# A change to a kernel

A Trainium2 kernel in Tile. Each change is traced through the code before it is run; then its result is given, and at the end why.

## The inputs

From the reference program:

~~~python
D_MODEL = 1024
BATCH = 1
SEQ = 1024
DEPTH = 1
HEAD_DIM = 64
HEADS_PER_GROUP = 4
DILATED_GROUPS = ((128, 1), (512, 4), (2048, 16))
N_ATTN_GROUPS = len(DILATED_GROUPS)
N_ATTN_HEADS = N_ATTN_GROUPS * HEADS_PER_GROUP
ATTN_WIDTH = N_ATTN_HEADS * HEAD_DIM
ATTN_OUT_WIDTH = HEADS_PER_GROUP * HEAD_DIM
BLOCK = 128
N_BUCKETS = 32
MAX_DISTANCE = 2048
NEG_INF = -1e30
SSM_GROUP = 16
SSM_WIDTH = 512
SSM_GROUPS = SSM_WIDTH // SSM_GROUP
SSM_STATE = 64
DT_MIN = 1e-3
DT_MAX = 1e-1
D_FF = 2816
EPS = 1e-6
IN_WIDTH = 3 * ATTN_WIDTH + SSM_WIDTH + 2 * D_MODEL
kernel_name = "hybrid_dilated_attn_s5_macaron"
~~~

The reference program's inputs, by name, type and shape:

~~~text
x: float32 [1, 1024, 1024]
ffn1_norm: float32 [1, 1024]
ffn1_w_gate: float32 [1, 1024, 2816]
ffn1_w_up: float32 [1, 1024, 2816]
ffn1_w_down: float32 [1, 2816, 1024]
mix_norm: float32 [1, 1024]
w_in: float32 [1, 1024, 4864]
gate_bias: float32 [1, 2048]
rel_bias_table: float32 [32, 12]
ssm_a_re: float32 [1, 32, 64]
ssm_a_im: float32 [1, 32, 64]
ssm_log_dt: float32 [1, 32]
ssm_b_re: float32 [1, 32, 64, 16]
ssm_b_im: float32 [1, 32, 64, 16]
ssm_c_re: float32 [1, 32, 16, 64]
ssm_c_im: float32 [1, 32, 16, 64]
ssm_d: float32 [1, 512]
ssm_w_glu: float32 [1, 512, 1024]
w_attn_branch: float32 [1, 256, 1024]
w_ssm_branch: float32 [1, 512, 1024]
w_out: float32 [1, 1024, 1024]
ffn2_norm: float32 [1, 1024]
ffn2_w_gate: float32 [1, 1024, 2816]
ffn2_w_up: float32 [1, 1024, 2816]
ffn2_w_down: float32 [1, 2816, 1024]
final_norm: float32 [1024]
~~~

## The kernel

This version passes the check below. Parts that the changes do not touch are left out, as marked.

~~~python
import math
from contextlib import ExitStack
import numpy as np
import concourse.bass as bass
import concourse.tile as tile
from concourse import mybir
from concourse._compat import with_exitstack
F32 = mybir.dt.float32
F32R = mybir.dt.float32r
I32 = mybir.dt.int32
AF = mybir.ActivationFunctionType
OP = mybir.AluOpType
AX = mybir.AxisListType
S = 1024
D = 1024
KD = 8
NT = 8
FF = 2816
NF = FF // 128
EPS = 1e-6
# ... lines 21 to 28 left out
class _Recorder:
    def __init__(self, engine, ops):
        self._engine, self._ops = engine, ops
    def __getattr__(self, name):
        f = getattr(self._engine, name)
        return lambda *a, **k: self._ops.append(lambda: f(*a, **k))
@with_exitstack
def tile_layer(ctx: ExitStack, tc: tile.TileContext, w, out: bass.AP, taps=None):
    nc = tc.nc
    ctx.enter_context(tc.manual_schedule())
    consts = ctx.enter_context(tc.tile_pool(name="consts", bufs=1))
    sb = ctx.enter_context(tc.tile_pool(name="sb", bufs=1))
    ps = ctx.enter_context(tc.tile_pool(name="ps", bufs=1, space=bass.MemoryType.PSUM))
    dram = ctx.enter_context(tc.tile_pool(name="dram", bufs=1, space=bass.MemoryType.DRAM))
    V, A, G, P = nc.vector, nc.scalar, nc.gpsimd, nc.tensor
    def bank(i):
        return ps.tile([128, 512], F32, name=f"bank{i}", tag=f"bank{i}")
    def slot(name, dt=F32):
        return sb.tile([128, 1024], dt, name=name, tag="g", bufs=41)
    def half_slot(name):
        return sb.tile([128, 512], F32, name=name, tag="h", bufs=15)
    def two(name):
        t = slot(name)
        return t[:, :512], t[:, 512:]
    def dt_(shape, name):
        return dram.tile(list(shape), F32, name=name)
    def split(hi, lo, src, scale=None, e=None):
        if scale is None:
            A.copy(out=hi, in_=src)
            (e or V).tensor_tensor(out=lo, in0=src, in1=hi.bitcast(F32), op=OP.subtract)
        else:
            A.activation(out=hi, in_=src, func=AF.Copy, scale=scale)
            V.scalar_tensor_tensor(lo, src, scale, hi.bitcast(F32), op0=OP.mult, op1=OP.subtract)
    pid = half_slot("pid")[:, :128]
    G.iota(pid, pattern=[[1, 128]], base=0, channel_multiplier=-1, allow_small_or_imprecise_dtypes=True)
    ident = consts.tile([128, 128], F32, name="ident")
    V.tensor_scalar(ident, pid, 0.0, None, op0=OP.is_equal)
    gains = consts.tile([128, 3, KD], F32, name="gains")
    gbias = consts.tile([128, 16], F32, name="gbias")
    loads, makes = [], []
    st = {"load": 0, "pre": 0, "make": 0, "use": 0, "ahead": 4, "rb": 4, "pre_ahead": 2}
    raws, units = {}, {}
    def load_to(n):
        while st["load"] < min(n, len(loads)):
            raws[st["load"]] = loads[st["load"]]()
            st["load"] += 1
    def pump(to):
        to = min(to, len(makes))
        while st["make"] < to:
            while st["pre"] < min(st["make"] + st["pre_ahead"], len(makes)):
                need, pre = makes[st["pre"]][:2]
                load_to(need)
                if pre:
                    pre()
                st["pre"] += 1
            units[st["make"]] = makes[st["make"]][2]()
            st["make"] += 1
            nx = makes[min(st["make"], len(makes) - 1)]
            load_to(nx[0] + min(st["rb"], nx[3]))
    def next_unit(ahead=None):
        n = st["use"]
        st["use"] += 1
        pump(n + 1 + (st["ahead"] if ahead is None else ahead))
        return units.pop(n)
    def pair(name):
        t = slot(name, F32R)
        return t[:, :512], t[:, 512:]
    def plain(dma):
        i = len(loads)
# ... lines 98 to 101 left out
        def make():
            hi, lo = slot("whi", F32R), slot("wlo", F32R)
            split(hi, lo, raws.pop(i), None, G)
            return hi, lo
        loads.append(load)
        makes.append((i + 1, None, make, 9))
    def small(src):
        i = len(loads)
        def load():
            r = half_slot("araw")
            nc.sync.dma_start(out=r, in_=src)
            return r
        def make():
            p = pair("ap")
            split(p[0], p[1], raws.pop(i))
            return p
        loads.append(load)
        makes.append((i + 1, None, make, 9))
# ... lines 120 to 123 left out
    def mm3(pt, lhs, rhs, start, stop, more=False):
        P.matmul(pt, lhsT=lhs[0], rhs=rhs[0], start=start, stop=False, skip_group_check=more)
        P.matmul(pt, lhsT=lhs[0], rhs=rhs[1], start=False, stop=False, skip_group_check=more)
        P.matmul(pt, lhsT=lhs[1], rhs=rhs[0], start=False, stop=stop, skip_group_check=more)
    HALF = (slice(0, 512), slice(512, 1024))
    def proj(pt, u, rhs, off=0, step=128, k0=0, k1=None):
        n = len(rhs)
        for k in range(k0, n if k1 is None else k1):
            kk = slice(off + step * k, off + step * k + 128)
            mm3(pt, (u[0][:, kk], u[1][:, kk]), rhs[k], k == 0, k == n - 1)
# ... lines 134 to 140 stand in the diff
        if dve:
            V.tensor_tensor_reduce(o, x, x, 1.0, 0.0, OP.mult, OP.add, acc)
        else:
            A.activation(out=o, in_=x, func=AF.Square, accum_out=acc)
        if i == 3:
            (V if t > 3 else G).tensor_scalar(acc, acc, 1.0 / D, EPS, op0=OP.mult, op1=OP.add)
# ... lines 147 to 152 stand in the diff
            E.tensor_scalar(m, r, r, z, op0=OP.mult, op1=OP.mult)
            E.tensor_scalar(r, m, 1.5, r, op0=OP.add, op1=OP.mult)
    pend = []
    def settle(left=0):
        while len(pend) > left:
            pend.pop(0)()
    def norm_to(t):
        h, i = divmod(t, 4)
        V.tensor_scalar(XN[t], X[t], SS[h][:, 1, i:i + 1], None, op0=OP.mult)
    def rstd_first(h, i0, i1, E):
        y, r, m, _, z = (SS[h][:, i, i0:i1] for i in range(5))
        E.tensor_scalar(y, y, 1.0 / D, EPS, op0=OP.mult, op1=OP.add)
        E.tensor_scalar(z, y, -0.5, None, op0=OP.mult)
        E.tensor_scalar(r.bitcast(I32), y.bitcast(I32), -0.5, float(0x5F3759DF), op0=OP.mult, op1=OP.add)
        for _ in range(3):
            E.tensor_tensor(out=m, in0=r, in1=r, op=OP.mult)
            E.tensor_tensor(out=m, in0=m, in1=z, op=OP.mult)
            if E is V:
                E.scalar_tensor_tensor(r, m, 1.5, r, op0=OP.add, op1=OP.mult)
            else:
                E.tensor_scalar(m, m, 1.5, None, op0=OP.add)
                E.tensor_tensor(out=r, in0=m, in1=r, op=OP.mult)
    def norm_act(t):
        h, i = divmod(t, 4)
        A.activation(out=XN[t], in_=X[t], func=AF.Copy, scale=SS[h][:, 1, i:i + 1])
    def turned(h, k, b):
        pt = bank(b)
        for i in range(4):
            P.transpose(pt[:, i * 128:(i + 1) * 128], XN[4 * h + i][:, k * 128:(k + 1) * 128], ident)
        return pt
    def h_seven(h, gi, banks, H, pts=None):
        def put(name, k, f, e=None):
            p = pair(name)
# ... lines 186 to 206 stand in the diff
                del XN[i]
            return
        t2 = [slot("t2") for _ in range(2)]
# ... lines 210 to 223 stand in the diff
            F["T3", k], F["b22", k] = two("F2")
            p1, p2 = (turned(h, 4 * j + k, banks[(2 * k + j) % len(banks)]) for j in range(2))
# ... lines 226 to 252 stand in the diff
    def seven(ap, c0):
        c = {}
        def load(d2):
            def f():
                r = slot("wraw").rearrange("p (k c) -> p k c", k=4)
                src = ap[512 * d2:512 * d2 + 512, c0:c0 + 256].rearrange("(k p) c -> p k c", p=128)
                nc.sync.dma_start(out=r, in_=src)
                c[f"a1{d2 + 1}"], c[f"a2{d2 + 1}"] = r[:, :, :128], r[:, :, 128:]
                return None
            return f
        def comb(name, a, b, op, into=None):
            def f():
                o = c[into] if into else half_slot(name).rearrange("p (k c) -> p k c", k=4)
                V.tensor_tensor(out=o, in0=c[a], in1=c[b], op=op)
                c[name] = o
            return f
        pre = {"S2": (comb("S1", "a21", "a22", OP.add), comb("S2", "S1", "a11", OP.subtract)),
               "S3": (comb("S3", "a21", "a11", OP.subtract, "a21"),),
               "S4": (comb("S4", "a12", "S2", OP.subtract, "S2"),)}
        def make(name):
            def f():
                p = pair("wp")
                pv = [x.rearrange("p (k c) -> p k c", k=4) for x in p]
                split(pv[0], pv[1], c[name])
                if name == "S1":
                    del c["S1"]
                return p
            return f
        return load(0), load(1), {n: ((lambda fs=pre[n]: [f() for f in fs]) if n in pre else None, make(n))
                                  for n in SEVEN}
    def seven_units(ms):
        i, us = len(loads), ms[:HEADS]
        for d in range(2):
            loads.extend(m[d] for m in us)
        for x, n in enumerate(FIRST):
            makes.extend((i + (j + 1 if x == 0 else len(us) + j + 1),) + m[2][n] + (min(x, 1) * 0,)
                         for j, m in enumerate(us))
        i = len(loads)
# ... lines 291 to 304 stand in the diff
        for k in range(4):
            kk = slice(128 * k, 128 * k + 128)
            mm3(pt, (a[0][:, kk], a[1][:, kk]), b[k], new and k == 0, k == 3, not new)
            if k == 1:
                yield MID
    class Stores(list):
        def extend(self, items):
            list.extend(self, [(2, o, t, None) for o, t in items])
        def add(self, o, t, then=None):
            self.append((2, o, t, then))
        def step(self):
            new = [(n - 1, *r) for n, *r in self]
            self[:] = [x for x in new if x[0] > 0]
            for n, o, t, then in new:
                if n <= 0:
                    nc.sync.dma_start(out=o, in_=t)
                    if then:
                        then()
# ... lines 323 to 332 stand in the diff
                A.activation(out=s1, in_=pt, func=AF.Copy, scale=scale(m))
            return s1
        def plus(m, o, pt, t):
            if scale(m) is None:
# ... lines 337 to 381 stand in the diff
                emit(m, (0, 0), pa, None)
                yield
            py = bank(b2)
            yield from product(py, next_unit(), H["T1"], True)
            used(m, "T1")
            s2 = half_slot("s2")
            plus(m, s2, py, s1)
            yield
            pz = bank(b1)
            yield from product(pz, next_unit(), H["T3"], True)
            used(m, "T3")
            emit(m, (1, 1), pz, s2)
            yield
            yield from product(py, next_unit(), H["b22"], False)
            used(m, "b22")
            emit(m, (0, 1), py, s1)
            yield
            yield from product(pz, next_unit(), H["T4"], False)
# ... lines 400 to 416 stand in the diff
                    A.activation(out=t, in_=pt, func=AF.Silu)
# ... lines 418 to 436 stand in the diff
                    if o == "S1":
                        ab["S1"], ab["S2"] = two("S12")
                    elif o not in ab:
                        ab[o] = half_slot(o)
                    G.tensor_tensor(out=ab[o], in0=ab[a], in1=ab[b], op=op)
                    store(o)
                return f
            def store(*names):
                late.extend((aD[c, LEFT.index(n)], ab[n]) for n in names)
            store((0, 0), (1, 0), (1, 1))
            slow.extend((tt("S1", (0, 1), (1, 1), OP.add), tt("S2", "S1", (0, 0), OP.subtract),
                         tt((0, 1), (0, 0), (0, 1), OP.subtract), tt("S4", (1, 0), "S2", OP.subtract)))
        def each():
# ... lines 450 to 456 stand in the diff
    LEFT = ((0, 0), (1, 0), "S2", "S1", "S4", (0, 1), (1, 1))
    def down_units(d, n, left):
        ev, od, t1 = {}, {}, {}
        def load(x, c, r):
            def f():
                x[c] = slot("wraw")
                nc.sync.dma_start(out=x[c], in_=d[128 * r:128 * r + 128, :])
            return f
        def tt(o, a, b, op):
            return lambda: G.tensor_tensor(out=o(), in0=a(), in1=b(), op=op)
        def t1_(c):
            def f():
                t1[c] = half_slot("T1")
                G.tensor_tensor(out=t1[c], in0=od[c][:, HALF[1]], in1=ev[c][:, HALF[0]], op=OP.subtract)
            return f
        for m in range(7):
            for c in range(n):
# ... lines 474 to 477 left out
                if m < 2:
                    loads.append(load((ev, od)[m], c, 2 * c + m))
                pre = {1: tt(e(1), o(1), e(1), OP.subtract), 2: tt(e(0), e(1), e(0), OP.add), 3: t1_(c),
                       4: tt(e(0), o(0), e(0), OP.subtract)}.get(m)
                raw = (e(0), o(0), e(0), lambda c=c: t1.pop(c), lambda c=c: od.pop(c)[:, HALF[1]], e(1),
                       lambda c=c: ev.pop(c)[:, HALF[0]])[m]
                def make(raw=raw):
                    p = pair("wp")
                    split(p[0], p[1], raw())
                    return p
                makes.append((len(loads), pre, make, 9))
                left(m, c)
    def down(n, src, scale, before, after, flag=None, tail=4):
        U1, U2, U4 = [{} for _ in range(3)]
        pts, late = {}, min(4, n - 1)
# ... lines 493 to 496 left out
        def onto(t, hh, v):
            V.scalar_tensor_tensor(X[t][:, HALF[hh]], v, scale, X[t][:, HALF[hh]], op0=OP.mult, op1=OP.add)
        def prod(m, side, new, tail, fin, first=None):
            U = {}
            def acc(c, i):
                wu, a = U[c]
                if new and c == 0:
                    pts[side, i] = bank(4 * side + i)
                tt = slice(128 * i, 128 * i + 128)
                mm3(pts[side, i], (a[0][:, tt], a[1][:, tt]), wu, new and c == 0, c == n - 1, not new)
            for c in range(n - tail):
                U[c] = next_unit(), next_unit()
                for i in range(4):
                    acc(c, i)
                del U[c]
                if first:
                    first(c)
                yield
            for i in range(4):
                if first:
                    first(n - tail + i)
                for c in range(n - tail, n):
                    if i == 0:
                        U[c] = next_unit(), next_unit()
                    acc(c, i)
                fin(i, pts[side, i])
                yield
        def keep1(i, pt):
            U1[i], U2[i] = two("U")
            A.copy(out=U1[i], in_=pt)
        def keep(U):
            def f(i, pt):
                if i not in U:
                    U[i], U[i + 1] = two("U")
                V.tensor_tensor(out=U[i], in0=pt, in1=U1[i], op=OP.add)
            return f
# ... lines 533 to 535 left out
        def mix0(c):
            if c < 4:
                onto(c, 0, pts.pop((0, c)))
                before(c, 0)
                onto(c, 1, U1.pop(c))
        def x1(c):
            if c == 0:
                load_x_(1)
            if late <= c < late + 4:
                i = c - late
                onto(4 + i, 1, U4.pop(i))
                onto(4 + i, 0, U2.pop(i))
# ... lines 548 to 556 left out
        yield from prod(0, 0, True, 1, keep1)
        yield from prod(1, 0, False, 1, lambda i, pt: None)
        yield from prod(2, 1, True, 1, keep(U2))
        yield from prod(3, 1, False, 1, keep(U4), x0)
        yield from prod(4, 1, False, 4, end0, mix0)
        if flag is not None:
            flag.append(True)
        yield from prod(5, 0, True, 1, lambda i, pt: onto(4 + i, 1, pt), x1)
        yield from prod(6, 0, False, tail, end1, x1_done)
    def when(flag, gen):
        while not flag:
            yield
        yield from gen
    Ed = dt_((12, 128, 384), "Ed")
    def later(n, gen):
        for _ in range(n):
            yield
        yield from gen
    E1 = dt_((12, 384), "E1")
    def bias_tables():
        for g, d in enumerate(DIL):
            tab = consts.tile([4, NB], F32, name=f"tab{g}")
            A.dma_start(out=tab, in_=w["rel_bias_table"][:, 4 * g:4 * g + 4].rearrange("b h -> h b"),
                        allow_slow_non_contiguous=True)
            e = half_slot("e")[:4, :384]
            G.memset(e, NEG)
            s = 0
            while s <= 128:
                b, s1 = _bucket(s * d), s
                while s1 < 128 and _bucket((s1 + 1) * d) == b:
                    s1 += 1
                V.tensor_copy(out=e[:, 255 - s1:256 - s], in_=tab[:, b:b + 1].to_broadcast([4, s1 - s + 1]))
                s = s1 + 1
            yield
            A.dma_start(out=E1[4 * g:4 * g + 4], in_=e)
            del e
            yield
        for _ in range(3):
            yield
        for h in range(12):
            A.dma_start(out=Ed[h], in_=E1[h:h + 1, :].to_broadcast([128, 384]))
            yield
# ... lines 599 to 619 left out
    def s5_base():
# ... lines 621 to 625 left out
        A.dma_start(out=raw[:, 0], in_=w["ssm_a_re"][0].rearrange("(p a) n -> p (a n)", a=2))
        A.dma_start(out=raw[:, 1], in_=w["ssm_a_im"][0].rearrange("(p a) n -> p (a n)", a=2))
        ld = sb.tile([16, 2], F32, name="ld", tag="ld")
        A.dma_start(out=ld, in_=w["ssm_log_dt"][0].rearrange("(p a) -> p a", a=2))
        A.dma_start(out=DC, in_=w["ssm_d"][0].rearrange("(u p) -> p u", p=128), allow_slow_non_contiguous=True)
# ... lines 631 to 637 left out
        pt = bank(7)
# ... lines 639 to 644 left out
        V = _Recorder(nc.vector, ops)
        ct = half_slot("ct")
        def tt(o, a, b, op):
            V.tensor_tensor(out=o, in0=a, in1=b, op=op)
# ... lines 649 to 682 left out
        k, r, r2, s, c, b1 = z[6], z[7], z[8], z[9], z[10], z[11]
# ... lines 684 to 703 left out
        V.tensor_scalar(c, c, 1.0, None, op0=OP.add)
        V.tensor_copy(out=zi[1], in_=k)
        V.tensor_scalar(zi[2], zi[1], 1, None, op0=OP.bitwise_and)
        V.tensor_copy(out=b1, in_=zi[2])
        V.tensor_scalar(zi[2], zi[1], 2, None, op0=OP.bitwise_and)
        ss, sc = z[12], z[13]
        V.tensor_copy(out=ss, in_=zi[2])
        tt(sc, ss, b1, OP.add)
        V.tensor_scalar(ss, ss, -1.0, 1.0, op0=OP.mult, op1=OP.add)
        V.tensor_scalar(z[14], sc, 1.0, None, op0=OP.is_ge)
        V.tensor_scalar(sc, sc, 3.0, None, op0=OP.is_lt)
# ... lines 715 to 724 left out
        are, aim = PW[:, 0, :, 1], PW[:, 1, :, 1]
# ... lines 726 to 738 left out
        V.reciprocal(out=den, in_=den)
# ... lines 740 to 783 left out
        V.tensor_copy(out=AIS[:, 1], in_=AW[:, 1, :, 0])
        V.tensor_reduce(out=DEL, in_=ident.rearrange("p (g c) -> p c g", c=16), axis=AX.X, op=OP.add)
# ... lines 786 to 806 left out
    def s5_tile(ut):
# ... lines 808 to 815 left out
        U = slot("U").rearrange("p (g x) -> p g x", g=8)
# ... lines 817 to 820 left out
        W, CA = two("W"), slot("CA")
# ... lines 822 to 825 left out
        for o, X_, lo, sg in ((W, BB, 0, 1), (CAv, CT, 1, -1)):
# ... lines 827 to 855 left out
        V.tensor_copy(out=ks[:, 144:256], in_=pk[:, 16:128])
# ... lines 857 to 890 left out
        E = m12[:, 256:384].rearrange("p (i q k) -> p i q k", i=2, q=4)
        V.tensor_copy(out=E[:, :, :, 0:15], in_=Vr[:, :, :, 0:15, T5 - 1])
# ... lines 893 to 901 left out
        t2 = half_slot("t2")[:, :480].rearrange("p (q k m) -> p q k m", q=4, k=15)
# ... lines 903 to 915 left out
        pts = (bank(6), bank(7))
# ... lines 917 to 934 left out
    def s5_all():
        for ut in range(4):
            for _ in s5_tile(ut):
                late5.step()
                yield
        while len(saved) < 22:
            yield
        fetch(0, "vqk")
        late5.flush()
        done["s5"] = 4
# ... lines 945 to 956 left out
    def attention():
        I, SS, PP, EX = {}, {}, {}, {}
        def nk(it, b):
            return 256 if (it % 3 == 0 and b > 0) or (it % 3 == 1 and b % 2) else 128
        def scores(it, b):
# ... lines 962 to 967 left out
            pts = [t[:, 256 * (b % 2):256 * (b % 2) + n] for t in I["pts"]]
# ... lines 969 to 988 left out
        def turn(it, b):
# ... lines 990 to 1086 left out
        V.tensor_tensor(out=nat(M, 4), in0=nat(R[0][:, 0], 4), in1=vw(R[1][:, 0], 4), op=OP.max)
        V.tensor_tensor(out=nat(M, 16), in0=nat(M, 16), in1=vw(R[2][:, 0], 16), op=OP.max)
        for g, d in enumerate(DIL):
            V.tensor_tensor(out=nat(Eg[:, g], d), in0=vw(R[g][:, 0], d), in1=nat(M, d), op=OP.subtract)
        A.activation(out=Eg, in_=Eg, func=AF.Exp)
# ... lines 1092 to 1094 left out
        V.tensor_tensor(out=nat(M, 4), in0=nat(R[0][:, 1], 4), in1=vw(R[1][:, 1], 4), op=OP.add)
        V.tensor_tensor(out=nat(M, 16), in0=nat(M, 16), in1=vw(R[2][:, 1], 16), op=OP.add)
        V.reciprocal(out=M, in_=M)
# ... lines 1098 to 1131 left out
        for _ in range(6):
# ... lines 1133 to 1141 left out
    MATS = [("u", 0), ("u", 1)] + [(n, g) for g in range(3) for n in "qkv"] + [("g", i) for i in range(8)]
    saved = set()
    def mixer_units():
        wi = w["w_in"][0]
        ms = [seven(wi, {"q": 0, "k": 768, "v": 1536, "u": 2304, "g": 2816}[n] + 256 * i) for n, i in MATS]
        seven_units(ms)
    def project(H, second_half, freed):
        tiles, late = {}, Stores()
        def emit(m, blk, pt, t):
# ... lines 1151 to 1192 left out
            def f(r):
                rv = r.rearrange("p (k a c) -> p k a c", k=4, a=2)
                for a in range(2):
                    nc.sync.dma_start(out=rv[:, :, a, :], in_=gl.rearrange("(k p) c -> p k c", p=128)
                                      [:, :, 512 * a + 128 * o:512 * a + 128 * o + 128])
# ... lines 1198 to 1205 left out
    MS = {}
    def tanh_half(o, x):
        A.activation(out=o, in_=x, func=AF.Tanh, scale=0.5)
    def gated(o, pt, t):
        V.scalar_tensor_tensor(o, t, 1.0, pt, op0=OP.add, op1=OP.mult)
# ... lines 1211 to 1266 left out
    def out_operands(wo):
        wr = {}
        def load(k):
            def f():
                wr[k] = slot("wraw")
                nc.sync.dma_start(out=wr[k], in_=wo[128 * k:128 * k + 128, :])
            return f
        def left(k, h):
            def make():
                p = pair("ap")
                split(p[0], p[1], raw_m[k // 2].pop((k % 2, h)))
                return p
            makes.append((len(loads), None, make, 9))
        def right(k, hh):
            def make():
                p = pair("wp")
                split(p[0], p[1], wr[k][:, HALF[hh]])
                if hh:
                    del wr[k]
                return p
            makes.append((len(loads), None, make, 9))
        for k in range(KD):
            loads.append(load(k))
# ... lines 1290 to 1292 left out
        for k in range(KD):
            left(k, 1)
    def out_product(src, before, after, flag):
        W, L, pts = {}, {}, {}
# ... lines 1297 to 1300 left out
        def acc(hh, i, k):
            if k == 0:
                pts[hh, i] = bank(4 * hh + i if flag == [] else i)
            tt = slice(128 * i, 128 * i + 128)
            mm3(pts[hh, i], (L[k][0][:, tt], L[k][1][:, tt]), W[k, hh], k == 0, k == KD - 1)
        def done_(t, hh):
            V.tensor_tensor(out=X[t][:, HALF[hh]], in0=pts.pop((hh, t % 4)), in1=X[t][:, HALF[hh]], op=OP.add)
            (after if hh else before)(t, hh)
        tail = 2
        for k in range(KD):
            if k == 1:
                load_x_(0)
            W[k, 0], W[k, 1], L[k] = next_unit(), next_unit(), next_unit()
            if k < KD - tail:
# ... lines 1315 to 1318 left out
                del L[k]
        for i in range(4):
            for hh in range(2):
                for k in range(KD - tail, KD):
# ... lines 1323 to 1325 left out
        L.clear()
        flag.append(True)
        for hh in range(2):
            tail = 4 if hh else 1
            for k in range(KD):
                if hh == 0:
                    L[k] = next_unit(2)
                    if k == 1:
                        load_x_(1)
                if k < KD - tail:
                    for i in range(4):
                        acc(hh, i, k)
                    del W[k, hh]
                    if hh:
                        del L[k]
                        pump(st["make"] + 1)
                    yield
            for i in range(4):
                for k in range(KD - tail, KD):
                    acc(hh, i, k)
                done_(4 + i, hh)
                if hh:
                    pump(st["make"] + 1)
                if hh or i == 3:
                    yield
            for k in range(KD - tail, KD):
                del W[k, hh]
    def attn_out():
# ... lines 1354 to 1359 left out
        for m in range(8):
            if m % 4 == 0:
                wa = next_unit()
# ... lines 1363 to 1365 left out
            ms, gm = MS.pop(m), ga.pop(m)
            for h in range(2):
                pa = bank((2 * m + h) % 4)
                proj(pa, wa, [tuple(x[:, HALF[h]] for x in oT[i]) for i in range(2)], 128 * (m % 4), 512)
                g = raw_m[m // 2][m % 2, h] = gm[:, HALF[h]]
                gated(g, pa, g)
                G.tensor_tensor(out=g, in0=g, in1=ms[:, HALF[h]], op=OP.add)
            yield
    X1, X2 = dt_((8, 128, 1024), "X1"), dt_((8, 128, 1024), "X2")
    def run(main, *side, often=()):
        side = list(side)
        for x in main:
            for s in list(side):
                if (x != MID or s in often) and next(s, "end") == "end":
                    side.remove(s)
        return side
    pace = [2]
    def fast(gen):
        n = 0
        while True:
            n += pace[0]
            while n >= 8:
                n -= 8
                if next(gen, "end") == "end":
                    return
            yield
    def drain(side):
        while side:
            for s in list(side):
                if next(s, "end") == "end":
                    side.remove(s)
# ... lines 1397 to 1400 left out
        for i in range(4):
            X[4 * h + i] = slot("x")
            nc.sync.dma_start(out=X[4 * h + i], in_=xin[4 * h + i])
    load_x(0)
    nc.sync.dma_start(out=gains[:, 0], in_=w["ffn1_norm"][0].rearrange("(k p) -> p k", p=128),
                      allow_slow_non_contiguous=True)
    ffn_units(1)
# ... lines 1408 to 1415 stand in the diff
        gain_in(1, "mix_norm")
        gain_in(2, "ffn2_norm")
        G.dma_start(out=gbias, in_=w["gate_bias"][0].rearrange("(m p) -> p m", p=128), allow_slow_non_contiguous=True)
        yield
    def sq_first(t, hh):
        squares(t, HALF[hh], 3)
# ... lines 1422 to 1430 stand in the diff
            settle(1)
# ... lines 1432 to 1475 stand in the diff
              when(half0, later(13, h_seven(0, 1, (4, 5, 6, 7), H)))))
    st.update(ahead=2, rb=3)
    pace[0] = 10
    freed = []
    def ssm_first(k):
        while len(freed) < k + 1:
# ... lines 1482 to 1488 stand in the diff
    pace[0] = 16
    side = run(ssm_out(), *side, often=(att,))
    drain(side)
    drain(run(attn_out()))
    oT.clear()
    H = {}
    half0 = []
    st.update(ahead=7, pre_ahead=2)
# ... lines 1497 to 1503 stand in the diff
        squares(t, HALF[hh], 3)
        V.tensor_tensor(out=X[t][:, HALF[hh]], in0=X[t][:, HALF[hh]], in1=fg[:, HALF[hh]], op=OP.mult)
    def to_out(t, hh):
        squares(t, HALF[hh], 0)
        h, i = divmod(t, 4)
        rstd(t, V if t > 3 else G)
        def g():
            r, o = SS[h][:, 1, i:i + 1], out[0, t * 128:(t + 1) * 128]
            A.activation(out=XN[t][:, HALF[1 - hh]], in_=X[t][:, HALF[1 - hh]], func=AF.Copy, scale=r)
            V.scalar_tensor_tensor(XN[t][:, HALF[hh]], X[t][:, HALF[hh]], r, fg[:, HALF[hh]],
                                   op0=OP.mult, op1=OP.mult)
            nc.sync.dma_start(out=o[:, HALF[hh]], in_=XN[t][:, HALF[hh]])
            A.dma_start(out=o[:, HALF[1 - hh]], in_=XN[t][:, HALF[1 - hh]])
        pend.append(g)
        settle(1 if t < 7 else 2)
    drain(run(down(NF // 2, tile_of(X2), 0.5, gain_first, to_out, tail=6)))
# ... lines 1520 to 1524 left out
def kernel(**inputs):
# ... lines 1526 to 1528 left out
    from concourse import mybir as _mybir
    from concourse.bass_utils import run_bass_kernel_spmd as _run
# ... lines 1531 to 1537 left out
    o = nc.dram_tensor("out_0_dram", (1, S, D), _mybir.dt.float32, kind="ExternalOutput").ap()
# ... lines 1539 to 1542 left out
~~~

## The check

Each version is built for the chip and then run in the instruction-level simulator with its race detector on. The run must end, and the outputs must be finite and agree with the reference within bounds. A version can fail by a data race, a semaphore race, a deadlock, NaN or inf, wrong values, a read of memory that it has not written, or a refusal by the build. The simulator fills memory that was never written with NaN and refuses most reads of bytes that still belong to an earlier tile. Tile gives a tile its slot at its first write; tiles of one tag take their slots in the order in which the code first writes them, while other ready work may be reordered; a deadlock over slots is found when the kernel is built.

## Change 1, to the kernel above

~~~diff
--- before.py
+++ after.py
@@ -134,7 +134,7 @@
     X, XN, SS = {}, {}, {}
     def squares(t, cs, i, dve=False):
         if t not in XN:
-            if t % 4 == 0:
+            if not any(u // 4 == t // 4 for u in XN):
                 SS[t // 4] = sb.tile([128, 5, 4], F32, name="ss", tag="ss", bufs=2)
             XN[t] = slot("xn")
         o, x, acc = XN[t][:, cs], X[t][:, cs], SS[t // 4][:, i, t % 4:t % 4 + 1]
@@ -147,6 +147,14 @@
     def rstd(t, E):
         y, r, m, p, z = (SS[t // 4][:, i, t % 4:t % 4 + 1] for i in range(5))
         E.tensor_scalar(y, y, 1.0 / D, p, op0=OP.mult, op1=OP.add)
+        E.tensor_scalar(z, y, -0.5, None, op0=OP.mult)
+        E.tensor_scalar(r.bitcast(I32), y.bitcast(I32), -0.5, float(0x5F3759DF), op0=OP.mult, op1=OP.add)
+        for _ in range(3):
+            E.tensor_scalar(m, r, r, z, op0=OP.mult, op1=OP.mult)
+            E.tensor_scalar(r, m, 1.5, r, op0=OP.add, op1=OP.mult)
+    def rstd_one(t, E):
+        y, r, m, _, z = (SS[t // 4][:, i, t % 4:t % 4 + 1] for i in range(5))
+        E.tensor_scalar(y, y, 1.0 / D, EPS, op0=OP.mult, op1=OP.add)
         E.tensor_scalar(z, y, -0.5, None, op0=OP.mult)
         E.tensor_scalar(r.bitcast(I32), y.bitcast(I32), -0.5, float(0x5F3759DF), op0=OP.mult, op1=OP.add)
         for _ in range(3):
@@ -186,21 +194,41 @@
             split(p[0], p[1], f, None, e)
             H[name][k] = p
         F = H.setdefault("F", {})
-        def first_blocks(k):
-            F["T1", k], F["T4", k] = two("F1")
+        def whole_hi(k, pt):
+            H[("b11", "b21")[k // 4]][k % 4] = p = pair("b")
+            A.activation(out=p[0], in_=pt, func=AF.Copy, scale=gains[:, gi, k:k + 1])
+            return p
+        def whole_lo(k, pt, p):
+            V.scalar_tensor_tensor(p[1], pt, gains[:, gi, k:k + 1], p[0].bitcast(F32), op0=OP.mult, op1=OP.subtract)
+        def whole_raw(k, pt):
+            if k < 4:
+                F["T1", k], F["T4", k] = two("F1")
+            A.activation(out=F[("T1", "T4")[k // 4], k % 4], in_=pt, func=AF.Copy, scale=gains[:, gi, k:k + 1])
         if h == 0:
             settle()
             H.update({n: [None] * 4 for n in ("b11", "b21", "b22", "T1", "T2", "T3", "T4")})
-            for k in range(KD):
-                n = ("b11", "b21")[k // 4]
-                pt = pts[k] if pts else turned(h, k, banks[k % len(banks)])
-                H[n][k % 4] = hi, lo = pair(n)
-                A.activation(out=hi, in_=pt, func=AF.Copy, scale=gains[:, gi, k:k + 1])
-                if not pts:
-                    if k < 4:
-                        first_blocks(k)
-                    A.activation(out=F[("T1", "T4")[k // 4], k % 4], in_=pt, func=AF.Copy, scale=gains[:, gi, k:k + 1])
-                V.scalar_tensor_tensor(lo, pt, gains[:, gi, k:k + 1], hi.bitcast(F32), op0=OP.mult, op1=OP.subtract)
+            if pts:
+                for k in range(4):
+                    whole_lo(k, pts[k], whole_hi(k, pts[k]))
+                whole_raw(0, pts[0])
+                whole_raw(1, pts[1])
+                yield
+                whole_raw(2, pts[2])
+                yield
+                whole_raw(3, pts[3])
+                whole_lo(4, pts[4], whole_hi(4, pts[4]))
+                yield
+                for k in (5, 6):
+                    whole_lo(k, pts[k], whole_hi(k, pts[k]))
+                for k in (4, 5, 6):
+                    whole_raw(k, pts[k])
+                del pts[:]
+                yield
+            for k in range(KD) if pts is None else (7,):
+                pt = turned(h, k, banks[k % len(banks)])
+                q = whole_hi(k, pt)
+                whole_raw(k, pt)
+                whole_lo(k, pt, q)
                 if k % 2:
                     yield
             for i in range(4):
@@ -210,14 +238,6 @@
         T2 = [t2[k // 2][:, HALF[k % 2]] for k in range(4)]
         def tt(e, o, a, b, op=OP.subtract):
             e.tensor_tensor(out=o, in0=a, in1=b, op=op)
-        if gi == 0:
-            for k in range(4):
-                first_blocks(k)
-            for n, o in (("b11", "T1"), ("b21", "T4")):
-                for k in range(4):
-                    hi, lo = H[n][k]
-                    tt(G, F[o, k], hi.bitcast(F32), lo.bitcast(F32), OP.add)
-                yield
         settle()
         for k in range(4):
             g1 = gains[:, gi, k:k + 1]
@@ -226,27 +246,21 @@
             A.activation(out=F["b22", k], in_=p2, func=AF.Copy, scale=gains[:, gi, 4 + k:5 + k])
             V.scalar_tensor_tensor(F["T1", k], p1, g1, F["T1", k], op0=OP.mult, op1=OP.subtract)
             tt(V, T2[k], F["b22", k], F["T1", k])
-            put("T2", k, T2[k])
-            V.scalar_tensor_tensor(F["T3", k], p1, g1, F["b22", k], op0=OP.mult, op1=OP.subtract)
             if k == 3:
                 for i in range(4, 8):
                     del XN[i]
             yield
+            V.scalar_tensor_tensor(F["T3", k], p1, g1, F["b22", k], op0=OP.mult, op1=OP.subtract)
+            put("T2", k, T2[k])
+            yield
         H["go"] = True
-        yield
-        for k in range(4):
-            put("T1", k, F["T1", k])
-            put("T3", k, F["T3", k])
-            del F["T1", k], F["T3", k]
-            tt(V, F["T4", k], F["T4", k], T2[k])
-        yield
-        del t2, T2
-        for i in range(2):
-            for k in (2 * i, 2 * i + 1):
-                put("b22", k, F["b22", k])
-                put("T4", k, F["T4", k])
-                del F["b22", k], F["T4", k]
-            yield
+        for n in ("T1", "T3", "b22", "T4"):
+            for k in range(4):
+                if n == "T4":
+                    tt(V, F[n, k], F[n, k], T2[k])
+                put(n, k, F[n, k])
+                del F[n, k]
+                yield
     HEADS = 4
     FIRST = ("a11", "a12", "S2")
     SEVEN = ("a11", "S2", "a12", "S1", "S3", "S4", "a22")
@@ -291,14 +305,36 @@
         for j, m in enumerate(us):
             makes.extend((i,) + m[2][n] + (max(0, 2 * j - 2),) for n in SEVEN if n not in FIRST)
         for m in ms[HEADS:]:
-            i = len(loads)
-            loads.extend(m[:2])
-            makes.extend((i + (1 if n == "a11" else 2),) + m[2][n] + (9,) for n in SEVEN)
+            matrix_units(m)
+    def matrix_units(m, names=SEVEN):
+        i = len(loads)
+        loads.extend(m[:2])
+        makes.extend((i + (1 if n == "a11" else 2),) + m[2][n] + (9,) for n in names)
+    EARLY, KEPT = 6, 2
+    def early_units(ms, again, n):
+        def some(us, d):
+            for m in us:
+                loads.append(m[d])
+                makes.append((len(loads),) + m[2][FIRST[d]] + (0,))
+        some(ms[:n], 0)
+        some(ms[:n], 1)
+        for m in ms[n:EARLY]:
+            some([m], 0)
+            some([m], 1)
+        i = len(loads)
+        makes.extend((i,) + m[2]["S2"] + (0,) for m in ms[:KEPT])
+        for m in ms[:KEPT]:
+            makes.extend((i,) + m[2][x] + (9,) for x in SEVEN if x not in FIRST)
+        for m in again:
+            matrix_units(m, [x for x in SEVEN if x not in FIRST[:2]])
+        for m in ms[EARLY:]:
+            matrix_units(m)
+    FFN_TURN = {1: 5, 2: 2}
     aD = dt_((NF // 2, 7, 128, 512), "aD")
     def ffn_units(i):
         g, u, d = (w[f"ffn{i}_w_{n}"][0] for n in ("gate", "up", "down"))
         ms = [seven(x, 256 * c) for c in range(NF // 2) for x in (g, u)]
-        seven_units(ms)
+        early_units(ms, [seven((g, u)[m % 2], 256 * (m // 2)) for m in range(KEPT, EARLY)], FFN_TURN[i])
         down_units(d, NF // 2, lambda n, c: small(aD[c, n]))
     MID = "in the middle of a product"
     def product(pt, a, b, new):
@@ -323,10 +359,15 @@
         def flush(self):
             while self:
                 self.step()
-    def sevens(H, second_half, n, banks, head_banks, spare, emit, each, scale=lambda m: None, freed=None):
-        head = {}
+    def sevens(H, second_half, n, banks, head_banks, spare, emit, each, scale=lambda m: None, freed=None, early=None):
+        head, two_s1 = {}, {}
         def keep(m, pt):
-            s1 = half_slot("s1")
+            if m < (EARLY if early else 0):
+                if m % 2 == 0:
+                    two_s1[m], two_s1[m + 1] = two("s1")
+                s1 = two_s1.pop(m)
+            else:
+                s1 = half_slot("s1")
             if scale(m) is None:
                 A.copy(out=s1, in_=pt)
             else:
@@ -337,45 +378,64 @@
                 V.tensor_tensor(out=o, in0=pt, in1=t, op=OP.add)
             else:
                 V.scalar_tensor_tensor(o, pt, scale(m), t, op0=OP.mult, op1=OP.add)
-        def first(ms):
-            for m in ms:
-                pa = bank(head_banks[m])
-                yield from product(pa, next_unit(), H["b11"], True)
-                head[m] = (pa, keep(m, pa))
+        def stepped(gen):
+            for x in gen:
                 next(second_half, None)
-                yield
-            for m in ms:
-                yield from product(head[m][0], next_unit(), H["b21"], False)
-                next(second_half, None)
-                yield
+                yield x
+            next(second_half, None)
+            yield
+        def head_a(m):
+            pa = bank(head_banks[m])
+            yield from product(pa, next_unit(), H["b11"], True)
+            head[m] = (pa, keep(m, pa))
+        def head_b(m):
+            yield from product(head[m][0], next_unit(), H["b21"], False)
+            if early:
+                pa, s1 = head[m]
+                emit(m, (0, 0), pa, None)
+                head[m] = (None, s1)
+        def head_t(m):
+            px = bank(spare[m])
+            yield from product(px, next_unit(), H["T2"], True)
+            plus(m, head[m][1], px, head[m][1])
+        def first():
+            a = early or HEADS
+            for f in (head_a, head_b):
+                for m in range(a):
+                    yield from stepped(f(m))
+            for m in range(a, EARLY if early else 0):
+                yield from stepped(head_a(m))
+                yield from stepped(head_b(m))
             while "go" not in H:
                 next(second_half)
                 yield
-            for m in ms:
-                px = bank(spare[m])
-                yield from product(px, next_unit(), H["T2"], True)
-                plus(m, head[m][1], px, head[m][1])
-                next(second_half, None)
-                yield
+            for m in range(KEPT if early else HEADS):
+                yield from stepped(head_t(m))
         def used(m, name):
             if freed is not None and m == n - 1:
                 del H[name]
                 freed.append(name)
+        def t2_product(m, b1, s1):
+            px = bank(b1)
+            yield from product(px, next_unit(), H["T2"], True)
+            used(m, "T2")
+            plus(m, s1, px, s1)
         def matrix(m):
             b0, b1, b2 = banks(m)
             if m in head:
                 pa, s1 = head.pop(m)
-                emit(m, (0, 0), pa, None)
+                if pa is not None:
+                    emit(m, (0, 0), pa, None)
+                if early and m >= KEPT:
+                    yield from t2_product(m, b1, s1)
+                    yield
             else:
                 pa = bank(b0)
                 yield from product(pa, next_unit(), H["b11"], True)
                 used(m, "b11")
                 s1 = keep(m, pa)
                 yield
-                px = bank(b1)
-                yield from product(px, next_unit(), H["T2"], True)
-                used(m, "T2")
-                plus(m, s1, px, s1)
+                yield from t2_product(m, b1, s1)
                 yield
                 yield from product(pa, next_unit(), H["b21"], False)
                 used(m, "b21")
@@ -400,17 +460,19 @@
             used(m, "T4")
             emit(m, (1, 0), pz, s1)
             yield
-        yield from first(range(HEADS))
+        yield from first()
         for m in range(n):
             for x in matrix(m):
+                next(second_half, None)
                 if x != MID:
-                    next(second_half, None)
                     each()
                 yield x
-    def gate_up(H, second_half):
+    def gate_up(H, second_half, turn, head_banks, spare):
         SG, late, AB, slow = {}, Stores(), {}, []
         def emit(m, blk, pt, sbf):
             c, up = divmod(m, 2)
+            if (0, 0) == blk and not up:
+                AB[c] = {}
             if not up:
                 t = half_slot("sg")
                 if sbf is None:
@@ -418,19 +480,18 @@
                 else:
                     V.tensor_tensor(out=t, in0=pt, in1=sbf, op=OP.add)
                     A.activation(out=t, in_=t, func=AF.Silu)
-                SG[blk] = t
+                SG[c, blk] = t
             else:
-                t = SG.pop(blk)
+                t = SG.pop((c, blk))
                 if sbf is None:
                     V.tensor_tensor(out=t, in0=pt, in1=t, op=OP.mult)
                 else:
                     u = half_slot("up")
                     V.tensor_tensor(out=u, in0=pt, in1=sbf, op=OP.add)
                     V.tensor_tensor(out=t, in0=u, in1=t, op=OP.mult)
-                AB[blk] = t
+                AB[c][blk] = t
                 if blk == (1, 0):
-                    combine_left(c, dict(AB))
-                    AB.clear()
+                    combine_left(c, AB.pop(c))
         def combine_left(c, ab):
             def tt(o, a, b, op):
                 def f():
@@ -450,7 +511,8 @@
             if slow:
                 slow.pop(0)()
             late.step()
-        yield from sevens(H, second_half, NF, lambda m: (0, 2, 4) if m % 2 == 0 else (1, 3, 5), (0, 1, 6, 7), (4, 2, 3, 5), emit, each)
+        yield from sevens(H, second_half, NF, lambda m: (0, 2, 4) if m % 2 == 0 else (1, 3, 5), head_banks, spare,
+                          emit, each, early=turn)
         while slow:
             slow.pop(0)()
         late.flush()
@@ -1408,8 +1470,9 @@
     mixer_units()
     out_units()
     ffn_units(2)
-    load_to(HEADS)
+    load_to(2)
     load_x(1)
+    load_to(5)
     def gain_in(i, nm):
         G.dma_start(out=gains[:, i], in_=w[nm][0].rearrange("(k p) -> p k", p=128), allow_slow_non_contiguous=True)
     def other_gains():
@@ -1422,9 +1485,9 @@
     def normed(keep, norm=norm_to):
         def f(t, hh):
             squares(t, HALF[hh], 0)
-            rstd(t, V if t > 3 else G)
             nc.sync.dma_start(out=keep[t], in_=X[t])
             def g():
+                rstd(t, V if t > 3 else G)
                 norm(t)
                 del X[t]
             pend.append(g)
@@ -1432,44 +1495,47 @@
         return sq_first, f
     H = {}
     ALL = slice(0, D)
-    pts = [bank(k) for k in range(KD)]
+    pts = [bank(k) for k in range(KD - 1)]
     def turn_first(i):
-        for k in range(KD):
-            P.transpose(pts[k][:, i * 128:(i + 1) * 128], XN[i][:, k * 128:(k + 1) * 128], ident)
+        for k, pt in enumerate(pts):
+            P.transpose(pt[:, i * 128:(i + 1) * 128], XN[i][:, k * 128:(k + 1) * 128], ident)
     squares(0, ALL, 0)
-    rstd_first(0, 0, 1, V)
+    rstd_one(0, V)
     norm_to(0)
     turn_first(0)
     squares(1, ALL, 0)
-    rstd_first(0, 1, 2, G)
+    rstd_one(1, G)
     for t in (2, 3):
         squares(t, ALL, 0)
     norm_act(1)
     turn_first(1)
-    rstd_first(0, 2, 4, V)
-    norm_to(2)
-    norm_act(3)
+    for t in (2, 3):
+        rstd_one(t, V)
+        norm_to(t)
+        turn_first(t)
     for i in range(4):
         del X[i]
-    turn_first(2)
-    turn_first(3)
     pump(1)
-    for i, _ in enumerate(h_seven(0, 0, None, H, pts)):
-        if i in (1, 3):
-            pump(1 + (i + 1) // 2)
+    start = h_seven(0, 0, (4,), H, pts)
+    next(start)
+    pump(3)
+    for t in (6, 7, 4, 5):
+        squares(t, ALL, 0, t < 6)
+    next(start)
+    pump(4)
+    next(start)
+    rstd_first(1, 0, 4, V)
+    next(start)
     del pts
     def late_half():
-        for t in range(4, 8):
-            squares(t, ALL, 0, t & 1)
-        rstd_first(1, 0, 4, V)
-        yield
+        yield
+        yield from start
         for t in range(4, 8):
             (norm_to, norm_act)[t % 2](t)
             del X[t]
-        for _ in range(1):
-            yield
-        yield from h_seven(1, 0, (2, 3, 4, 5), H)
-    drain(run(gate_up(H, late_half()), later(30, other_gains()), later(40, bias_tables()), later(60, s5_base())))
+        yield
+        yield from later(6, h_seven(1, 0, (4, 5, 6, 7), H))
+    drain(run(gate_up(H, late_half(), FFN_TURN[1], (7, 0, 1, 2, 3, 0), (1, 2)), later(30, other_gains()), later(40, bias_tables()), later(60, s5_base())))
     H = {}
     half0 = []
     drain(run(down(NF // 2, tile_of(xin), 0.5, *normed(X1), half0),
@@ -1482,7 +1548,7 @@
             yield
         yield from ssm_in(k)
     att = fast(att_all())
-    side = run(project(H, later(0, h_seven(1, 1, (1, 2, 6, 7), H)), freed), s5_all(),
+    side = run(project(H, later(5, h_seven(1, 1, (1, 2, 6, 7), H)), freed), s5_all(),
                att, att_sum(0), att_sum(1),
                *(ssm_first(k) for k in range(4)),
                often=(att,))
@@ -1497,7 +1563,7 @@
     drain(run(out_product(tile_of(X1), *normed(X2, norm_act), half0),
               when(half0, later(9, h_seven(0, 2, (4, 5, 6, 7), H)))))
     st.update(ahead=4, rb=4, pre_ahead=2)
-    drain(run(gate_up(H, later(1, h_seven(1, 2, (2, 3, 4, 5), H)))))
+    drain(run(gate_up(H, later(6, h_seven(1, 2, (2, 3, 4, 5), H)), FFN_TURN[2], (6, 7, 0, 1, 6, 7), (0, 1))))
     fg = slot("fgain")
     A.dma_start(out=fg, in_=w["final_norm"][None, :].to_broadcast([128, D]))
     def gain_first(t, hh):
~~~

### Trace

1. The diff, hunk by hunk.
 - `squares`: the `ss` tile (bufs=2) is made when no member of the half is in `XN`.
 - `rstd` is kept and `rstd_one` added, on columns of `SS`.
 - `h_seven`, h == 0: seven transposed banks 0..6 come in; block k = 7 is turned through bank 4; raw copies go straight to `F`. h == 1: two steps per k, then 16 steps, one `put` each, in the order T1, T3, b22, T4.
 - `early_units` replaces `seven_units` for both FFNs: EARLY 6, KEPT 2, matrices 2..5 loaded again.
 - `sevens`: first products of six matrices; `s1` in tag `g` (41 slots) through `two("s1")`; `second_half` is stepped at MID too.
 - `gate_up`: `SG` and `AB` keyed by c; head banks (7,0,1,2,3,0) or (6,7,0,1,6,7).
 - Start-up: `load_to(2)`, `load_x(1)`, `load_to(5)`; `rstd` moves into `g`; delays become 6, 5 and 6.

2. `squares` runs for t = 6, 7, 4, 5. At t = 6, `XN` holds only 0..3, so SS[1] is made; t = 7, 4, 5 find the group present. `squares(t, ALL, 0)` fills row 0 columns 2, 3, 0, 1, and `rstd_first(1, 0, 4, V)` follows all four. `rstd_one` reads rows 0, 1, 2, 4, each written before it is read. In `normed`, `rstd` now precedes `norm(t)` inside the same closure. The statistics close.

3. Is `F` complete without `first_blocks`? `whole_raw(k)` for k = 0..3 makes the pair F["T1",k], F["T4",k] and writes T1. For k = 4..7 it writes T4. `del pts[:]` leaves an empty list, which is not None, so `(7,)` is taken; `turned(0, 7, banks[0])` uses bank 4 after pts[4] was last read. b21[3] is put at the second step, before any `head_b`. Closed.

4. Does the order of units match their use (FFN 1, n = 5)? Indices 0..4 are a11, 5..9 a12, 10 and 11 are matrix 5's pair, 12 and 13 S2 of matrices 0 and 1, 14..17 S1, S3, S4, a22 of matrix 0, 18..21 of matrix 1, and from 22 S2, S1, S3, S4, a22 of matrix 2. `first` consumes five `head_a`, five `head_b`, one pair, two `head_t`; `matrix(0)` takes T1, T3, b22, T4; `matrix(2)` starts with `t2_product`. They agree. Values close. Load d2 = 0 supplies a11 and a21, d2 = 1 supplies a12 and a22, matching FIRST.

5. Banks in FFN 1. Product p steps `second_half` at numbers 2p+1 and 2p+2. `late_half`: step 1 yields, 2 does k = 7, 3 norms, 4..9 wait, 10 starts `h_seven` with banks 4 and 5. Step 12 takes banks 6 and 7; it comes after `head_b(0)` (p = 5) has ended and `emit` has read bank 7. Matrix 5 takes bank 0 after matrix 1's emit. The spare banks 1 and 2 were released by matrices 2 and 3. FFN 2: heads use 6, 7, 0, 1 while `h_seven` uses 2..5. Closed.

6. Are `put` results ready? FFN 1: k = 3 ends at step 17; T1 is put at 18..21, T3 at 22..25, b22 at 26..29, T4 at 30..33. S1×T1 is p = 14 (from step 29), T3 p = 15 (31), b22 p = 16 (33), T4 p = 17 (35). Each operand precedes its product in code. Closed as to order.

7. Do 41 slots of `g` suffice around steps 22..25? Each `pair`, `two` and `wraw` takes one slot. `next_unit` keeps four units ahead. Making index 13 sets `nx = makes[14]`, whose entry is `(i,) + ... + (9,)` with i = 12, so `load_to(12 + min(4, 9))` brings in loads 12..15, the second copies of matrices 2 and 3. That happens in `head_b(4)` (p = 9), before the T3 puts. The old entries had `max(0, 2 * j - 2)`, zero for the first two matrices.

8. Live tiles when T3, k = 3 is put, step 25, within `head_t(0)` (p = 12, units made through 16):
 - b11 4, b21 4, T2 4, T1 4, T3 4: 20.
 - F1 pairs 4 (T4 raw is still wanted), F2 pairs 4 (b22 raw), `t2` 2: 30.
 - `s1` pairs 3: 33.
 - Kept raw loads 0, 1, 5, 6: load 0 is released by the S3 split (index 15); 1, 5, 6 remain: 36.
 - Again loads 12..15: 40.
 - Units 12..16: 45.

9. Which of these can go without later tiles? The TensorEngine can run p = 12, 13 (S2×T2) in banks 1 and 2 and p = 14 (S1×T1) in bank 4, since T1 and T2 are complete; three units go. Unit 15 multiplies T3 and needs T3[3], the tile being placed; unit 16 comes after it. 45 − 3 = 42 against 41.

10. Can anything else be freed? Load 5 goes with the a22 split (index 17), whose `wp` is first written later in the same tag. Load 1 needs index 19. F2 needs the b22 puts, also later tiles of `g`. `t2` and F1 need the T4 steps. `s1` of matrices 0 and 1 is needed until `matrix(1)` ends. Loads 12..15 need indices from 22. Tiles of one tag are first written in code order, so the chain closes on itself: T3[3] waits for a slot, and every release comes after a tile behind T3[3].

11. Is the method consistent with the passing version? There T1 and T3 were put together at the end of `head_t(0)`: at most 30 plus eight raw loads, 38, and the four live units, S2×T2 three times and S1×T1, could all run. 38 ≤ 41, so it fits. The new version adds three `s1` slots and four prefetched loads, and drops most of the raw loads.

12. FFN 2: T3[3] comes at step 22, the end of p = 10. Live without releasable units: 30 + 3 + 4 kept + 4 again = 41. Next, p = 11 makes index 15, whose `wp` is a 42nd tile, while load 0 is released only by that split. The same shortage. The margin is one slot in both places, and left-out lines (the body of `put`) could shift it.

13. `project`: four heads, steps 1..16, `h_seven` from step 6 on banks 1, 2, 6, 7; its head banks are in left-out lines. The older delay 0 already overlapped these banks with the heads. No finding from printed lines.

14. Weighing: values, unit order, banks and statistics close. The one finding is the slot count of `g`, 42 against 41 in a cycle, met in FFN 1 when the kernel is built. It rests on a one-slot margin, so the forecast is a slot deadlock with moderate confidence.

Verdict before the run: it deadlocks (chance of passing: 42 in 100).

### Result

The version deadlocked.

~~~text
DeadlockException: Deadlock detected!
Tile bank2_691 (needed by I-696, InstMatmult from kernel.py::125) is waiting for a slot of tag 'bank2' (without tag= or offset=, a tile's tag is its name) of pool 'ps' (bufs=1); all of that tag's slots are held by bank2_642.
Tile T3_629 (needed by I-630, InstTensorCopy from kernel.py::57) is waiting for a slot of tag 'g' of pool 'sb' (bufs=41); all of that tag's slots are held by F1_225, F1_227, F1_244, F1_249, F2_388, F2_425, F2_461, F2_500, T1_538, T1_558, T1_569, T1_583, T2_414, T2_451, T2_489, T2_528, T3_593, T3_606, T3_616, b_213, b_216, b_219, b_222, b_251, b_266, b_269, b_300, s1_293, s1_345, s1_384, t2_386, t2_387, wp_597, wp_620, wraw_110, wraw_276, wraw_305, wraw_544, wraw_546, wraw_548, wraw_550.
If the tiles on a line above must be live at the same time, raise bufs= for their tag or give some of them another tag.
  line 1605, in kernel: with _tile.TileContext(nc) as tc:
~~~

## Trying a fix

Steps 7 to 10 found this: T3_629 is T3, k = 3, short of tag 'g' (41 slots). wraw_544, 546, 548 and 550 are the four early reloads, wp_597 and wp_620 units 15 and 16. The kept matrices' `(9,)` must become zero, postponing those reloads beyond the puts.

~~~diff
--- before.py
+++ after.py
@@ -325,5 +325,5 @@
         makes.extend((i,) + m[2]["S2"] + (0,) for m in ms[:KEPT])
         for m in ms[:KEPT]:
-            makes.extend((i,) + m[2][x] + (9,) for x in SEVEN if x not in FIRST)
+            makes.extend((i,) + m[2][x] + (0,) for x in SEVEN if x not in FIRST)
         for m in again:
             matrix_units(m, [x for x in SEVEN if x not in FIRST[:2]])
~~~

With 0, loads 12 to 15 wait for the making of unit 21, at p = 17, after the last T4 put. T3[3] then needs 38 slots of 41, and the b22 and T4 puts at most about 40. At p = 17 six loads come together: 28 operand tiles, 3 `s1` and 6 raws leave four slots for units, which keep running. Tag `h` and left-out tiles of `g` remain the risk. Chance of passing: 66 in 100.

The patched version passed the check.

The run confirms that moving the four reloads behind the puts is enough to pass; it was not run on a chip, nor the two FFNs apart. The patch cures the fault, giving up only the reloads' early start. The risks named for tag `h` and left-out tiles did not arise. "must become zero" is too strong: by the same count `(1,)` would bring one reload early, 39 slots at T3[3], though that value was not run. Another place is the order of the puts, also untried.

## Why change 1 failed

The rule is in the stated check: first writes within a tag follow code order, so a slot whose release needs a tile of that tag first written behind the waiting tile cannot help it. Before the change, each k's T1 and T3 were put together, then b22 beside T4, and `s1` took slots of `h`. The bank line is the same knot: the T3 product needs the bank that head_t(1)'s `plus` drains on the Vector queue, behind the T3 split.

On a chip. The build stops while the instructions are being ordered, so no program exists and nothing reaches a chip.

The trace in hindsight. Steps 7 to 10 decided it, and their count is the message's 41 holders plus the waiting tile.

One false statement: step 12 says "left-out lines (the body of `put`)". The body is printed: `p = pair(name)`, the `split` and `H[name][k] = p`. That doubt had no basis.

The result settles the one-slot margin in FFN 1. The shortage that step 12 claims for FFN 2 was not shown by the failing run. The patched version builds with the reloads postponed in both FFNs, so it does not have it, but neither FFN was tested alone. Step 13 rested on left-out head banks, and the patched version passes with them.

To carry over. When a change moves tiles into a tag, loads earlier, or alters the order in which buffers are consumed, check which halves share a slot: a slot is freed only at the last use of both halves. Then count the live tiles of the tag, prefetched loads and unused units included, at each first write whose count the change can raise.
